# A change to a kernel

A Trainium2 kernel in Tile. Each change is traced through the code before it is run; then its result is given, and at the end why.

## The inputs

From the reference program:

~~~python
D_MODEL = 1024
BATCH = 1
SEQ = 256
DEPTH = 2
GRID_W = 64
CTX_LEN = 256
EPS = 1e-6
NEG_INF = -1e30
N_MOD = 6
D_FF = 4 * D_MODEL
ROPE_BASE = 10000.0
HY_WIDTH = D_MODEL // 2
HY_SHORT = 3
HY_EMB = 33
HY_BANDS = (HY_EMB - 1) // 2
HY_HIDDEN = 64
HY_TARGET = 1e-2
HY_FAST_PCT = 0.3
HY_SLOW_PCT = 1.5
HY_MIN_DECAY = -math.log(HY_TARGET) / HY_SLOW_PCT
HY_MAX_DECAY = -math.log(HY_TARGET) / HY_FAST_PCT
ATT_HEADS = 8
ATT_KV_HEADS = 2
ATT_GROUP = ATT_HEADS // ATT_KV_HEADS
HEAD_DIM = 64
ATT_WIDTH = ATT_HEADS * HEAD_DIM
KV_WIDTH = ATT_KV_HEADS * HEAD_DIM
WINDOW = 128
BLOCK = 128
EV_IN = 3 * HY_WIDTH + ATT_WIDTH + 2 * KV_WIDTH
EV_OUT = HY_WIDTH + ATT_WIDTH
RET_HEADS = 4
RET_DK = D_MODEL // RET_HEADS
RET_DV = 2 * RET_DK
RET_CHUNK = 128
RET_QK = RET_HEADS * RET_DK
RET_V = RET_HEADS * RET_DV
OD_IN = 2 * RET_QK + 3 * RET_V
OD_OUT = RET_V
N_EVEN = (DEPTH + 1) // 2
N_ODD = DEPTH // 2
kernel_name = 'hybrid_hyena_swa_retention_dit'
~~~

The reference program's inputs, by name, type and shape:

~~~text
x: float32 [1, 256, 1024]
c: float32 [1, 1024]
ctx: float32 [1, 256, 1024]
c_ctx: float32 [1024]
ada_w: float32 [2, 1024, 6144]
ada_b: float32 [2, 6144]
norm_mix_g: float32 [2, 1024]
norm_mlp_g: float32 [2, 1024]
mlp_w1: float32 [2, 1024, 4096]
mlp_w2: float32 [2, 4096, 1024]
ev_w_in: float32 [1, 1024, 2304]
ev_w_out: float32 [1, 1024, 1024]
hy_conv_w: float32 [1, 3, 1536]
hy_conv_b: float32 [1, 1536]
hy_w1: float32 [1, 33, 64]
hy_b1: float32 [1, 64]
hy_w2: float32 [1, 64, 64]
hy_b2: float32 [1, 64]
hy_w3: float32 [1, 64, 1024]
hy_freq: float32 [1, 64]
hy_decay: float32 [1, 2, 512]
hy_bias: float32 [1, 512]
attn_sink: float32 [1, 8]
od_w_in: float32 [1, 1024, 8192]
od_w_out: float32 [1, 2048, 1024]
ret_log_rate: float32 [1, 2, 4]
final_g: float32 [1024]
~~~

## The kernel

This version passes the check below. Parts that the changes do not touch are left out, as marked.

~~~python
import math
import numpy as np
import concourse.bass as bass
import concourse.tile as tile
from concourse import mybir
F32 = mybir.dt.float32
F32R = mybir.dt.float32r
BF16 = mybir.dt.bfloat16
AF = mybir.ActivationFunctionType
ALU = mybir.AluOpType
AX = mybir.AxisListType
P = 128
D = 1024
KT = 8
SEQ = 256
TOK = 512
D_FF = 4096
EPS = 1e-6
GRID_W = 64
HY = 512
NFREQ = 256
NEG = -1e30
TWO_PI = 2.0 * math.pi
MAGIC = 1.5 * 2.0**23
RET_HEADS = 4
PRIO = 400
NORM_PRIO = 700
START_PRIO = 2000
T2_MLP, T2_EVEN, T2_ODD = 8, 8, 6
EVEN_MORE = 1
SH_A, SC_A, G_A, SH_M, SC_M, G_M = range(6)
PAR = {}
# ... lines 33 to 40 left out
N_PAR = _n
CST = {}
# ... lines 43 to 46 left out
N_CST = _n
def unit_list():
    u = []
    def a(name, kts, c0):
        u.append((name, tuple(kts), tuple(range(c0, c0 + 128))))
    def b(name, cols, js=range(4)):
        for j in js:
            u.append((name, (2 * j, 2 * j + 1), tuple(cols)))
    def mlp(layer):
        def w1(g):
            if g == 0:
                b(f"w1_{layer}", range(512))
            for m in range(4 if g == 0 else 0, 8):
                a(f"w1_{layer}", range(8), g * 1024 + m * 128)
        def w2(g):
            for m in range(8):
                a(f"w2_{layer}", range(8 * g, 8 * g + 8), m * 128)
# ... lines 64 to 69 left out
    def qcols(t):
        return [*range(iq + 64 * t, iq + 64 * t + 64), *range(iq + 64 * (4 + t), iq + 64 * (4 + t) + 64)]
    b("ev_in", [*range(ik, ik + 128), *range(iv, iv + 128), *qcols(0), *qcols(1)])
    for t in (2, 3):
        u.append(("ev_in", tuple(range(8)), tuple(qcols(t))))
    for i in range(4):
        a("ev_in", range(8), 512 + 128 * i)
# ... lines 77 to 91 left out
    mlp(1)
    return u
def od_out_units(u, hd):
    for mp in range(4):
        u.append(("od_out", tuple(range(4 * hd, 4 * hd + 4)), tuple(range(256 * mp, 256 * mp + 256))))
class Build:
    def __init__(self, tc, I, out, dbg=None):
        self.tc, self.nc, self.I, self.out, self.dbg = tc, tc.nc, I, out, dbg
        nc = self.nc
        self.V, self.S, self.G, self.PE = nc.vector, nc.scalar, nc.gpsimd, nc.tensor
        self.queue = []
        self.n_units = len(unit_list())
        self.unit_made = 0
    def dump(self, name, ap):
        if self.dbg is not None and name in self.dbg:
            self.nc.sync.dma_start(self.dbg[name], ap)
    def mm(self, o, lhsT, rhs, start, stop):
        return self.PE.matmul(o, lhsT=lhsT, rhs=rhs, start=start, stop=stop)
    def mm3(self, o, lhs, rhs, first, last):
        (lh, ll), (rh, rl) = lhs, rhs
        self.mm(o, lh, rh, first, False)
        self.mm(o, lh, rl, False, False)
        self.last_mm = self.mm(o, ll, rh, False, last).ins
    def tt(self, o, a, b, op, eng=None):
        (eng or self.V).tensor_tensor(o, a, b, op=op)
    def lo(self, o, x, hi, eng=None):
        self.tt(o, x, hi.bitcast(F32), ALU.subtract, eng)
    def psm(self):
        return self.ps.tile([P, 512], F32, tag="m", name="psm", bufs=3)
    def psa(self):
        return self.ps.tile([P, 512], F32, tag="a", name="psa", bufs=3)
    def four(self):
        return [self.psm(), self.psm(), self.psm(), self.psa()]
    def psd(self):
        return self.ps.tile([P, 512], F32, tag="d", name="psd", bufs=1)
    def psn(self):
        return self.ps.tile([P, 512], F32, tag="n", name="psn", bufs=1)
    def t2(self, n=512):
        return self.tmp2.tile([P, n], F32, tag="t2", name="t2", bufs=self.n_t2)
    def nq(self):
        return self.tmp.tile([P, 512], F32, tag="nq", name="nq", bufs=4)
    def raw(self, src):
        t = self.wp.tile([P, 1024], F32, tag="raw", name="raw", bufs=5)
        self.last_dma = self.nc.sync.dma_start(t, src).ins
        return t
    def make_unit(self):
        with self.tc.high_priority(PRIO):
            src = self.raw(self.I["w"][self.unit_made])
            hi = self.wp.tile([P, 1024], F32R, tag="wh", name="wh", bufs=3)
            lo = self.wp.tile([P, 1024], F32R, tag="wl", name="wl", bufs=3)
            self.S.copy(hi, src)
            self.lo(lo, src, hi)
        self.unit_made += 1
        return hi, lo
    def unit(self, ahead=2):
        while len(self.queue) < ahead and self.unit_made < self.n_units:
            self.queue.append(self.make_unit())
        return self.queue.pop(0)
    def ada_mm(self, ps, kt, j, n, rhs):
        self.PE.matmul(
            ps[32 * j : 32 * j + 32, 0:n], lhsT=self.csil[:, kt, :], rhs=rhs,
            start=kt == 0, stop=kt == 7, tile_position=(0, 32 * j),
        )
    def ada_out(self, layer, ps, n, runs):
        sb = self.tmp.tile([P, n], F32, tag="ad", name="ad", bufs=1)
        self.S.copy(sb, ps[:, 0:n])
        yield 1
        nb = n // P
        ps2 = ps
        for b in range(nb):
            self.PE.transpose(ps2[:, P * b : P * b + P], sb[:, P * b : P * b + P], self.ident)
        src = ps2[:, 0:n].rearrange("p (b j x) -> p j b x", b=nb, j=4)
        for vec, kt, nk, f in runs:
            nj = nk // nb
            m = self.mod[layer][:, vec, kt : kt + nk]
            p0 = PAR[f"ada_b{layer}"][0] + 8 * vec + kt
            bias = self.par[:, p0 : p0 + nk].rearrange("p (j b) -> p j b", b=nb).unsqueeze(3).to_broadcast([P, nj, nb, 2])
            self.tt(m.rearrange("p (j b) i -> p j b i", b=nb), src[:, f // nb : f // nb + nj, :, 0:2], bias, ALU.add)
            if vec in (SC_A, SC_M):
                g0 = PAR[("mix_g" if vec == SC_A else "mlp_g") + str(layer)][0] + kt
                g = self.par[:, g0 : g0 + nk].unsqueeze(2).to_broadcast([P, nk, 2])
                self.V.scalar_tensor_tensor(m, m, 1.0, g, op0=ALU.add, op1=ALU.mult)
    def ada_first(self, fg):
        raws = []
        for c in range(4):
            if c == 2:
                self.queue.append(self.make_unit())
            raws.append(self.raw(self.I["ada0"][fg, c]))
            self.last_load = self.last_dma
        ps = self.psd() if fg % 2 == 0 else self.psa()
        for c in range(4):
            for h in range(2):
                for j in range(4):
                    self.ada_mm(ps, 2 * c + h, j, P, raws[c][:, 512 * h + P * j : 512 * h + P * j + P])
            if c < 3:
                yield 1
        for _ in self.ada_out(0, ps, P, [(SH_A, 2 * fg, 2, 0), (SC_A, 2 * fg, 2, 2)]):
            yield 1
        yield 1
    def ada(self, layer, *vecs):
        ps = self.psd()
        n = 256 * len(vecs)
        for kt in range(KT):
            raws = [self.raw(self.I["ada"][layer, v, kt]) for v in vecs]
            for j in range(4):
                c = j * n
                self.ada_mm(ps, kt, j, n, raws[c // 1024][:, c % 1024 : c % 1024 + n])
            if kt == KT - 1:
                for _ in self.ada_out(layer, ps, n, [(v, 0, 8, 8 * i) for i, v in enumerate(vecs)]):
                    pass
            yield
    def more(self, n=1):
        for _ in range(n):
            while self.adas:
                try:
                    next(self.adas[0])
                    break
                except StopIteration:
                    self.adas.pop(0)
    def all_adas(self):
        while self.adas:
            self.more()
    def square(self, kt, g):
        sq = self.nq()
        self.S.activation(sq[:, g], self.res[:, kt, g], AF.Square)
        return sq
    def sums(self, T, n):
        acc = self.nq()
        g = slice(0, T)
        first = self.square(0, g)
        for kt in range(1, n):
            sq = self.square(kt, g)
            self.tt(acc[:, g], (first if kt == 1 else acc)[:, g], sq[:, g], ALU.add)
        return acc
    def rstd(self, acc, n, g, psr):
        V = self.V
        N = g.stop - g.start
        nt = N // P
        for kt in range(n, KT - 1):
            sq = self.square(kt, g)
            self.tt(acc[:, g], acc[:, g], sq[:, g], ALU.add)
        parts = [acc] + ([self.square(KT - 1, g)] if n < KT else [])
        rs = self.inv_sqrt(self.rstd_sums(parts, g), nt, D)
        self.across(rs, nt, psr[:, g], self.nq())
        return psr[:, g]
    def rstd_sums(self, parts, g):
        nt = (g.stop - g.start) // P
        ps = self.psa()
        for i, x in enumerate(parts):
            for t in range(nt):
                ts = slice(g.start + t * P, g.start + t * P + P)
                self.mm(ps[:, 2 * t : 2 * t + 2], x[:, ts], self.ones[:, 0:2], i == 0 and t == 0, i == len(parts) - 1 and t == nt - 1)
        return ps[:, 0 : 2 * nt].rearrange("p (t x) -> p t x", x=2)[:, :, 0]
    def across(self, rs, n, ps, dg):
        dg = dg[:, : n * P]
        self.tt(
            dg.rearrange("p (t j) -> p t j", t=n),
            self.ident.unsqueeze(1).to_broadcast([P, n, P]),
            rs.unsqueeze(2).to_broadcast([P, n, P]), ALU.mult,
        )
        self.mm(ps, self.ones, dg, True, True)
    def inv_sqrt(self, x, n, count, eps=EPS):
        V = self.V
        v, r, a = (self.small.tile([P, 4], F32, tag=f"nw{i}", name="nw")[:, :n] for i in range(3))
        self.S.activation(r, x, AF.Sqrt, bias=self.eps if eps else 0.0, scale=1.0 / count)
        V.tensor_scalar(v, x, 1.0 / count, eps, op0=ALU.mult, op1=ALU.add)
        V.reciprocal(r, r)
        V.scalar_tensor_tensor(a, r, -0.5, r, op0=ALU.mult, op1=ALU.mult)
        self.tt(a, a, v, ALU.mult)
        V.scalar_tensor_tensor(r, a, 1.5, r, op0=ALU.add, op1=ALU.mult)
        return r
    def modulated(self, layer, sh, sc, psr, h, kt, g):
        mod = self.mod[layer]
        t = self.nq()
        hi, lo = h[kt]
        parts = []
        for i in range(2):
            s = slice(max(g.start, SEQ * i), min(g.stop, SEQ * i + SEQ))
            if s.start < s.stop:
                parts.append((s, mod[:, sc, kt, i : i + 1], mod[:, sh, kt, i : i + 1]))
        for s, a, b in parts:
            r = psr[:, s.start - g.start : s.stop - g.start]
            self.V.scalar_tensor_tensor(t[:, s], self.res[:, kt, s], a, r, op0=ALU.mult, op1=ALU.mult)
            self.S.activation(hi[:, s], t[:, s], AF.Identity, bias=b)
        for s, a, b in parts:
            self.last_v = self.V.scalar_tensor_tensor(lo[:, s], t[:, s], b, hi[:, s].bitcast(F32), op0=ALU.add, op1=ALU.subtract).ins
    def norm(self, layer, sh, sc, T, h):
        acc = self.sums(T, 5)
        lat, ctx = slice(0, SEQ), slice(SEQ, TOK)
        with self.tc.high_priority(NORM_PRIO):
            both = self.psn()
            psr = self.rstd(acc, 5, lat, both)
            mod = lambda r, kt, g: self.modulated(layer, sh, sc, r, h, kt, g)
            for kt in range(4):
                mod(psr, kt, lat)
            if T == TOK:
                psc = self.rstd(acc, 5, ctx, both)
                mod(psr, 4, lat)
                mod(psr, 5, lat)
                for kt in range(6):
                    mod(psc, kt, ctx)
                    if kt < 2:
                        mod(psr, 6 + kt, lat)
                mod(psc, 6, ctx)
                mod(psc, 7, ctx)
            else:
                for kt in range(4, 8):
                    mod(psr, kt, lat)
    def split(self, pool, tag, src, n):
        hi = pool.tile([P, n], F32R, tag=tag, name="hi")
        lo = pool.tile([P, n], F32R, tag=tag, name="lo")
        self.S.copy(hi, src)
        self.lo(lo, src, hi)
        return hi, lo
    def add_res(self, ps, layer, vec, m, g):
        for i in range(2):
            s = slice(max(g.start, SEQ * i), min(g.stop, SEQ * i + SEQ))
            if s.start < s.stop:
                r = self.res[:, m, s]
                self.V.scalar_tensor_tensor(r, ps[:, s], self.mod[layer][:, vec, m, i : i + 1], r, op0=ALU.mult, op1=ALU.add)
    def proj_split(self, h, T, lag=2):
        pss = self.four()
        us = {}
        def part(j, g, first, last):
            if j not in us:
                us[j] = self.unit()
            wh, wl = us[j]
            for x in range(2):
                kt = 2 * j + x
                for m in range(4):
                    c = x * 512 + m * 128
                    self.mm3(
                        pss[m][:, g], (wh[:, c : c + 128], wl[:, c : c + 128]), (h[kt][0][:, g], h[kt][1][:, g]),
                        first and x == 0, last and x == 1,
                    )
# ... lines 327 to 335 left out
        return pss
    def proj_k(self, h, pss, kts, first, last, u=None, x0=0, ms=range(4)):
        wh, wl = u or self.unit()
        for x, kt in enumerate(kts):
            for m in ms:
                c = (x + x0) * 512 + m * 128
                self.mm3(pss[m], (wh[:, c : c + 128], wl[:, c : c + 128]), h[kt], first and x == 0, last and x == len(kts) - 1)
    def proj_a(self, h, T, ps=None, u=None, g=None, first=True, last=True):
        ps = self.psm() if ps is None else ps
        wh, wl = u or self.unit()
        g = g or slice(0, T)
        for kt in range(8):
            c = kt * 128
            self.mm3(
                ps[:, g], (wh[:, c : c + 128], wl[:, c : c + 128]), (h[kt][0][:, g], h[kt][1][:, g]),
                first and kt == 0, last and kt == 7,
            )
        return ps
    def tail(self, h, T, layer, vec, ms):
        if T == SEQ:
            for m in ms:
                self.add_res(self.proj_a(h, T), layer, vec, m, slice(0, T))
            return
        us = [self.unit() for _ in ms]
        pss = [self.psm() for _ in ms]
        for i in range(2):
            g = slice(SEQ * i, SEQ * i + SEQ)
            for m, u, ps in zip(ms, us, pss):
                self.proj_a(h, T, ps, u, g)
                self.add_res(ps, layer, vec, m, g)
    def mlp(self, layer, T, spread=0):
        tc = self.tc
        with tc.tile_pool(name=f"mlp{layer}", bufs=1, reuse_waits="tile") as pool:
# ... lines 369 to 371 left out
            if layer == 1:
                with self.tc.issue_after(self.last_mm):
                    self.all_adas()
            hid = {}
            def evac(g, m, ps):
                if m == 0:
                    hid[g] = [
                        (pool.tile([P, 4 * T], F32R, tag="hh", name="hh", bufs=4), pool.tile([P, 4 * T], F32R, tag="hl", name="hl", bufs=4))
                        for _ in range(2)
                    ]
                hh, hl = hid[g][m // 4]
                sl = slice((m % 4) * T, (m % 4) * T + T)
                r = self.t2()
                self.S.activation(r[:, :T], ps[:, :T], AF.Relu)
                q = self.t2()
                self.tt(q[:, :T], r[:, :T], r[:, :T], ALU.mult)
                self.S.copy(hh[:, sl], q[:, :T])
                self.lo(hl[:, sl], q[:, :T], hh[:, sl])
            def w1(g):
                m0 = 0
                if g == 0:
                    for m, ps in enumerate(self.proj_split(h, T)):
                        evac(g, m, ps)
                    m0 = 4
                for m in range(m0, 8):
                    evac(g, m, self.proj_a(h, T))
                    self.more(spread)
            def w2(g):
                hs = []
                for kt in range(8):
                    hh, hl = hid[g][kt // 4]
                    sl = slice((kt % 4) * T, (kt % 4) * T + T)
                    hs.append((hh[:, sl], hl[:, sl]))
                for m in range(5 if g == 3 else 8):
                    self.add_res(self.proj_a(hs, T), layer, G_M, m, slice(0, T))
                if g == 3:
                    self.tail(hs, T, layer, G_M, (5, 6, 7))
# ... lines 409 to 413 left out
    def h_tiles(self, pool, T):
        h = []
        for i in range(2):
            hh = pool.tile([P, 4 * T], F32R, tag=f"hx{i}", name="hx")
            hl = pool.tile([P, 4 * T], F32R, tag=f"hy{i}", name="hy")
            h += [(hh[:, j * T : j * T + T], hl[:, j * T : j * T + T]) for j in range(4)]
        return h
    def sine(self, o, ps, n, par):
        V = self.V
        fr, b = par
        a = self.t2()[: 64, :n]
        k = self.t2()[: 64, :n]
        V.tensor_scalar(a, ps, b, fr, op0=ALU.add, op1=ALU.mult)
        yield
        V.tensor_scalar(k, a, 1.0 / TWO_PI, MAGIC, op0=ALU.mult, op1=ALU.add)
        yield
        V.tensor_scalar(k, k, MAGIC, None, op0=ALU.subtract)
        yield
        c1 = 6.28125
        c2 = float(np.float32(np.round((TWO_PI - c1) * 2**21) / 2**21))
        c3 = float(np.float32(TWO_PI - c1 - c2))
        for c in (c1, c2, c3):
            V.scalar_tensor_tensor(a, k, -c, a, op0=ALU.mult, op1=ALU.add)
            yield
        lim = 3.1415925
        V.tensor_scalar(a, a, lim, -lim, op0=ALU.min, op1=ALU.max)
        self.S.activation(o, a, AF.Sin)
    def filter_loads(self, pool):
        nc, I = self.nc, self.I
        self.hp = pool.tile([64, 384], F32, tag="c2", name="hyp")
        nc.sync.dma_start(self.hp, I["hyp"])
        row = pool.tile([1, 1536], F32, tag="pt", name="row")
        nc.sync.dma_start(row, I["hyrow"])
        for i in range(4):
            nc.sync.dma_start(self.res[:, 2 * i : 2 * i + 2], I["x"][:, 2 * i : 2 * i + 2])
        w3 = pool.tile([64, 1024], F32, tag="pt", name="w3")
        nc.sync.dma_start(w3, I["w3"])
        self.filter_in = w3, row
    def start(self, pool, h):
        tc, nc, V, S = self.tc, self.nc, self.V, self.S
        hp, (w3, row) = self.hp, self.filter_in
        everything = slice(0, TOK)
        engines = {mybir.EngineType.PE, mybir.EngineType.Activation, mybir.EngineType.DVE}
        b1, b2, fr = (self.par[:64, PAR["hy"][0] + i : PAR["hy"][0] + i + 1] for i in range(3))
        t0 = CST["tneg"][0]
        hid = pool.tile([64, 512], F32, tag="c2", name="hid")
        dexp = pool.tile([P, 2, 2, 512], F32, tag="zt", name="dexp")
        ht = pool.tile([P, 2, 2, 512], F32, tag="zt", name="ht")
        def steps(g, n=99):
            for _ in range(n):
                if next(g, 0) == 0:
                    break
        with tc.manual_schedule(engines=engines):
            sq = {}
            def square(kt):
                sq[kt] = self.t2()
                S.activation(sq[kt], self.res[:, kt], AF.Square)
            def add(a, b, eng=None):
                self.tt(sq[a], sq[a], sq.pop(b), ALU.add, eng)
            def table(f):
                S.activation(self.small.tile([P, 4], F32, tag="pre", name="pre")[:, 0:1], self.eps, f)
            table(AF.Silu)
            c0 = PAR["cc"][0]
            S.activation(self.csil[:, :, 0:2], self.par[:, c0 : c0 + 16].rearrange("p (k i) -> p k i", i=2), AF.Silu)
            table(AF.Sin)
            S.activation(row[:, 0:1024], row[:, 0:1024], AF.Abs)
            pm1 = self.psa()
            self.mm(pm1[:64, :256], hp[:, 0:64], hp[:, 64:320], True, True)
            square(0)
            square(1)
            dec = []
            for i in range(2):
                dec.append(self.psm())
                self.mm(dec[i], self.ones[0:1, :], row[:, 512 * i : 512 * i + 512], True, True)
            sine = self.sine(hid[:, 0:256], pm1[:64, :256], 256, (fr, b1))
            steps(sine, 6)
            square(2)
            steps(sine)
            add(0, 2)
            square(3)
            add(1, 3, self.G)
            pm2 = self.psa()
            self.mm(pm2[:64, :256], hp[:, 320:384], hid[:, 0:256], True, True)
            square(4)
            square(5)
            add(0, 4)
            add(1, 5, self.G)
            square(6)
            square(7)
            sine = self.sine(hid[:, 256:512], pm2[:64, :256], 256, (fr, b2))
            steps(sine, 2)
            add(0, 6)
            steps(sine, 2)
            add(0, 7)
            steps(sine, 2)
            add(0, 1)
            steps(sine)
            table(AF.Sqrt)
            ada = self.ada_first(0)
            steps(ada, 1)
            rs = self.rstd_sums([sq[0]], everything)
            rs = self.inv_sqrt(rs, 4, D)
            steps(ada, 1)
            psh = [self.psa(), self.psa()]
            for i in range(2):
                self.mm(psh[i], hid[:, 256:384], w3[:, 512 * i : 512 * i + 512], True, True)
            psr = self.psn()
            self.across(rs, 4, psr, self.t2())
            steps(ada, 1)
            def exps(t):
                for i in range(2):
                    S.activation(dexp[:, t, i], dec[i], AF.Exp, scale=self.cst[:, t0 + t : t0 + t + 1])
            def hts(t):
                for i in range(2):
                    self.tt(ht[:, t, i], psh[i], dexp[:, t, i], ALU.mult)
            exps(0)
            steps(ada, 1)
            exps(1)
            nxt = self.ada_first(1)
            steps(ada)
            for fg in range(4):
                ks = (2 * fg, 2 * fg + 1)
                ada = nxt
                for kt in ks:
                    self.modulated(0, SH_A, SC_A, psr, h, kt, everything)
                    if kt == 0:
                        hts(0)
                        pss = self.four()
                u = self.queue.pop(0)
                pk = lambda x, ms: self.proj_k(h, pss, ks[x : x + 1], fg == 0 and x == 0, fg == 3 and x == 1, u, x, ms)
                if fg < 3:
                    steps(ada, 1)
                pk(0, (0, 1))
                if fg < 3:
                    steps(ada, 1)
                pk(0, (2, 3))
                pk(1, (0,))
                if fg < 3:
                    steps(ada, 1)
                pk(1, (1, 2))
                if fg < 3:
                    steps(ada, 1)
                pk(1, (3,))
                if fg == 0:
                    psh = [self.psa(), self.psa()]
                    for i in range(2):
                        self.mm(psh[i], hid[:, 384:512], w3[:, 512 * i : 512 * i + 512], True, True)
                    hts(1)
                if fg < 3:
                    if fg < 2:
                        nxt = self.ada_first(fg + 2)
                    steps(ada)
        V.memset(ht[0:1, 0, 1, :], 0.0)
        self.ht = ht
        return pss
    def filter_norm(self, pool):
        nc, V, S, G = self.nc, self.V, self.S, self.G
        ht = self.ht
        acc = None
        for i in range(4):
            sq = self.t2()
            S.activation(sq, ht[:, i // 2, i % 2], AF.Square)
            if i:
                self.tt(acc, acc, sq, ALU.add, G)
            else:
                acc = sq
        rs = self.inv_sqrt(self.rstd_sums([acc], slice(0, 512)), 4, 1, 0.0)
        rn = pool.tile([P, 512], F32, tag="c2", name="rn")
        psr = self.psa()
        self.across(rs, 4, psr, self.t2())
        S.copy(rn, psr)
        bias = self.hybias = pool.tile([P, 512], F32, tag="c2", name="hybias")
        ps = self.psa()
        self.mm(ps, self.ones[0:1, :], self.filter_in[1][:, 1024:], True, True)
        S.copy(bias, ps)
        eo = self.eo = pool.tile([P, 2, 2, 512], F32, tag="zt", name="eo")
        self.tt(eo[:, 0], ht[:, :, 0], ht[:, :, 1], ALU.add)
        self.tt(eo[:, 1], ht[:, :, 0], ht[:, :, 1], ALU.subtract)
        self.rn = rn
    def filter(self, pool):
        nc, V, S = self.nc, self.V, self.S
        eo, rn, bias = self.eo, self.rn, self.hybias
        dft = self.dft_raw
        w0 = CST["wf"][0]
        self.hr = pool.tile([P, 2, 512], F32, tag="hr", name="hr")
        self.hi = pool.tile([P, 2, 512], F32, tag="hi", name="hi")
        self.hn = pool.tile([P, 512], F32, tag="hn", name="hn")
        def spec(o, tab, which, ft, real):
            ps = self.psa()
            for t in range(2):
                self.mm(ps, dft[:, tab, t, ft * 128 : ft * 128 + 128], eo[:, which, t], t == 0, t == 1)
            a = self.t2()
            self.tt(a, ps, rn, ALU.mult)
            if real:
                self.tt(a, a, bias, ALU.add)
            S.activation(o, a, AF.Copy, scale=self.cst[:, w0 + ft : w0 + ft + 1])
        for ft in range(2):
            spec(self.hr[:, ft], 0, 0, ft, True)
            spec(self.hi[:, ft], 1, 1, ft, False)
        V.memset(self.hi[0:1, 0, :], 0.0)
        spec(self.hn, 1, 0, 0, True)
        t = self.t2()
        S.copy(t[0:1, :], self.hn[0:1, :])
        S.copy(self.hn, self.hr[:, 0])
        S.copy(self.hn[0:1, :], t[0:1, :])
    def conv(self, ps, idx, u=None):
        w0, b0 = PAR["conv_w"][0], PAR["conv_b"][0]
        w = [self.par[:, w0 + 12 * j + idx : w0 + 12 * j + idx + 1] for j in range(3)]
        u = self.t2() if u is None else u
        self.S.activation(u, ps, AF.Identity, scale=w[1], bias=self.par[:, b0 + idx : b0 + idx + 1])
        pv = ps.rearrange("p (g t) -> p g t", g=2)
        uv = u.rearrange("p (g t) -> p g t", g=2)
        self.V.scalar_tensor_tensor(uv[:, :, 1:], pv[:, :, :-1], w[0], uv[:, :, 1:], op0=ALU.mult, op1=ALU.add)
        self.V.scalar_tensor_tensor(uv[:, :, :-1], pv[:, :, 1:], w[2], uv[:, :, :-1], op0=ALU.mult, op1=ALU.add)
        return u
    def rope2d(self, ps, pool):
        x = self.t2()
        self.S.copy(x, ps)
        sw = self.t2()
        lat = x[:, :SEQ]
        self.V.stream_shuffle(sw[:, :SEQ], lat, mask=[(i + 16) % 32 for i in range(32)])
        self.tt(sw[:, :SEQ], sw[:, :SEQ], self.rope[:, 1], ALU.mult)
        self.tt(lat, lat, self.rope[:, 0], ALU.mult)
        self.tt(lat, lat, sw[:, :SEQ], ALU.add)
        return self.split(pool, "c2", x, 512)
    def even(self):
        tc, nc, V, S, G, I = self.tc, self.nc, self.V, self.S, self.G, self.I
        with tc.tile_pool(name="even", bufs=1, reuse_waits="tile") as pool0:
            class Sized:
                bufs = {"c2": 10, "zt": 2, "x0": 1, "y": 4, "pt": 2}
                def tile(self, shape, dt, tag, name):
                    return pool0.tile(shape, dt, tag=tag, name=name, bufs=self.bufs.get(tag, 1))
            pool = Sized()
            self.tmp2, self.n_t2 = pool0, T2_EVEN
            self.rope = pool.tile([P, 2, SEQ], F32, tag="rope", name="rope")
            self.mask = pool.tile([P, 2, P], BF16, tag="mask", name="mask")
            self.identb = pool.tile([P, P], BF16, tag="identb", name="identb")
            self.dft_raw = pool.tile([P, 3, 2, 256], F32, tag="x0", name="dftraw")
            hy = [pool.tile([P, 2048], F32R, tag="y", name="hy") for _ in range(4)]
# ... lines 653 to 658 left out
            with tc.issue_after(self.last_load):
                nc.sync.dma_start(self.dft_raw, I["dft"])
                nc.sync.dma_start(self.rope, I["rope2"])
                mask_f = self.t2(256)
                nc.sync.dma_start(mask_f, I["mask2"])
            self.filter_norm(pool)
            self.filter(pool)
            V.tensor_copy(self.mask, mask_f.rearrange("p (a b) -> p a b", a=2))
            V.tensor_copy(self.identb, self.ident)
            pk, pv, pq0, pq1 = pss
            k = self.rope2d(pk, pool)
            q = [self.rope2d(pq0, pool)]
            vsb = self.t2()
            S.copy(vsb, pv)
            vz = [pool.tile([P, 4, P], F32R, tag=f"v{x}", name="v") for x in range(2)]
# ... lines 674 to 678 left out
            self.lo(vz[1], pvt3, vz[0])
            q.append(self.rope2d(pq1, pool))
            dft = []
            for tab in range(3):
                th = pool.tile([P, 2, 256], F32R, tag=f"dh{tab}", name="dh")
                tl = pool.tile([P, 2, 256], F32R, tag=f"dl{tab}", name="dl")
                S.copy(th, self.dft_raw[:, tab])
                self.lo(tl, self.dft_raw[:, tab], th)
                dft.append((th, tl))
            zt = [pool.tile([P, 4, 512], F32R, tag="zt", name="zt") for _ in range(2)]
            x1 = {}
            x0 = None
            def item(n):
                nonlocal x0
                if n < 2:
                    q.append(self.rope2d(self.proj_a(h, TOK), pool))
                elif n < 10:
                    i = (n - 2) // 2
# ... lines 697 to 699 left out
                    z = self.conv(self.proj_a(h, TOK), 8 + i)
                    self.tt(z, x1.pop(i), z, ALU.mult)
                    pz = self.psm()
                    for t in range(4):
# ... lines 704 to 708 left out
                else:
                    if x0 is None:
                        x0 = pool.tile([P, 4, 512], F32, tag="x0", name="x0")
                    self.conv(self.proj_a(h, TOK), n - 10, x0[:, n - 10])
            cat = [None] * 8
            heads = [self.attention(pool, t, u, k, vz, cat) for t in range(4) for u in range(2)]
            n_item = 0
            def items(n):
                nonlocal n_item
                for _ in range(n):
                    if n_item < 14:
                        item(n_item)
                        n_item += 1
                        self.more(EVEN_MORE)
            self.adas = [self.ada(0, G_A, SH_M), self.ada(0, SC_M, G_M)]
            self.qs = q
            next(heads[0])
            items(1)
            for n in range(8):
                next(heads[n])
                items(1)
                if n < 7:
                    next(heads[n + 1])
                if n % 4 != 3:
                    items(1)
                next(heads[n])
            items(14)
            S.activation(self.small.tile([P, 4], F32, tag="pre", name="pre"), self.last_sm, AF.Sqrt)
            Y = {}
            for g in range(2):
                yh = pool.tile([P, 2, 2, 512], F32R, tag="y", name="yh")
                yl = pool.tile([P, 2, 2, 512], F32R, tag="y", name="yl")
                Y[g] = (yh, yl)
                for ft in range(2):
                    fs = slice(ft * 128, ft * 128 + 128)
                    zz = []
                    for tab in range(2):
                        ps = self.psa()
                        for t in range(2):
                            self.mm3(ps, (dft[tab][0][:, t, fs], dft[tab][1][:, t, fs]), (zt[0][:, 2 * g + t], zt[1][:, 2 * g + t]), t == 0, t == 1)
                        zz.append(ps)
                    zr, zi = zz
                    hr, hi = self.hr[:, ft], self.hi[:, ft]
                    hr2 = hr if ft else self.hn
                    for ri, (a1, b1, a2, b2, op) in enumerate(((zr, hr, zi, hi, ALU.subtract), (zr, hi, zi, hr2, ALU.add))):
                        a, b = self.t2(), self.t2()
                        self.tt(a, a1, b1, ALU.mult)
                        self.tt(b, a2, b2, ALU.mult)
# ... lines 757 to 763 left out
            ch = pool.tile([P, 4, 512], F32R, tag="zt", name="ch")
            cl = pool.tile([P, 4, 512], F32R, tag="zt", name="cl")
            for ct in range(4):
                ps = self.psa()
                cs = slice(ct * P, ct * P + P)
                for g in range(2):
                    n = 0
                    for ft in range(2):
                        for ri in range(2):
# ... lines 773 to 777 left out
                            n += 1
                u = self.t2()
                self.tt(u, ps, x0[:, ct], ALU.mult)
                S.copy(ch[:, ct], u)
# ... lines 782 to 789 left out
    def attention(self, pool, t, u, k, vz, cat):
        V, S, G = self.V, self.S, self.G
# ... lines 792 to 798 left out
        mx, sm, nm, es = (self.small.tile([P, 4], F32, tag=f"at{i}", name="at") for i in range(4))
        e = []
        for x in range(3):
            ps = self.psa()
            if x < 2:
                self.mm3(ps, (qh[:, x * P : x * P + P], ql[:, x * P : x * P + P]), (kh, kl), True, False)
                kb = (1 - x) * P
                self.mm(ps[:, kb : kb + P], self.identb, self.mask[:, x], False, True)
                V.reduce_max(mx[:, x : x + 1], ps, axis=AX.X)
            else:
                for c in range(2):
                    o = SEQ + c * P
                    self.mm3(ps[:, c * SEQ : c * SEQ + SEQ], (qh[:, o : o + P], ql[:, o : o + P]), (kh[:, SEQ:], kl[:, SEQ:]), True, True)
                V.reduce_max(mx[:, 2:4], ps.rearrange("p (c k) -> p c k", c=2), axis=AX.X)
            xs = slice(x, x + 1) if x < 2 else slice(2, 4)
            V.tensor_scalar(nm[:, xs], mx[:, xs], -0.125, nsink, op0=ALU.mult, op1=ALU.min)
            p = self.t2()
            for c in range(2 if x == 2 else 1):
                cs = slice(c * SEQ, c * SEQ + SEQ) if x == 2 else slice(0, 512)
                S.activation(p[:, cs], ps[:, cs], AF.Exp, bias=nm[:, x + c : x + c + 1], scale=0.125, accum_out=sm[:, x + c : x + c + 1])
            e.append(p)
        S.activation(es, nm, AF.Exp, bias=sink, scale=1.0)
        self.tt(sm, sm, es, ALU.add)
        V.reciprocal(sm, sm)
        self.last_sm = sm
        for x in range(3):
            for c in range(2 if x == 2 else 1):
                pc = e[x][:, c * SEQ : c * SEQ + SEQ] if x == 2 else e[x]
                V.tensor_scalar(pc, pc, sm[:, x + c : x + c + 1], None, op0=ALU.mult)
        yield
        pth = pool.tile([P, 6, SEQ], F32R, tag="pt", name="pth")
        ptl = pool.tile([P, 6, SEQ], F32R, tag="pt", name="ptl")
        for x in range(3):
            p = e[x]
            pt = self.psm()
            if x < 2:
                for kt in range(4):
                    self.PE.transpose(pt[:, kt * P : kt * P + P], p[:, kt * P : kt * P + P], self.ident)
                src = pt.rearrange("p (k c) -> p k c", k=4)
                dst = slice(0, 4), slice(x * P, x * P + P)
            else:
                for c in range(2):
                    for kt in range(2):
                        self.PE.transpose(pt[:, kt * SEQ + c * P : kt * SEQ + c * P + P], p[:, c * SEQ + kt * P : c * SEQ + kt * P + P], self.ident)
                src = pt.rearrange("p (k c) -> p k c", k=2)
                dst = slice(4, 6), slice(0, SEQ)
            S.copy(pth[:, dst[0], dst[1]], src)
            self.lo(ptl[:, dst[0], dst[1]], src, pth[:, dst[0], dst[1]])
        yield
        psv = self.psn()
        vh, vl = vz
        for kt in range(4):
# ... lines 851 to 853 left out
        if u == 0:
            cat[4 + t] = tuple(pool.tile([P, 512], F32R, tag="c2", name="cat") for _ in range(2))
        hi, lo = cat[4 + t]
        S.copy(hi[rows], psv[rows])
        self.lo(lo[rows], psv[rows], hi[rows])
        yield
    def odd(self):
        tc, nc, V, S, G, I = self.tc, self.nc, self.V, self.S, self.G, self.I
        with tc.tile_pool(name="odd", bufs=1, reuse_waits="tile") as pool:
            self.tmp2, self.n_t2 = pool, T2_ODD
            h = self.h_tiles(pool, TOK)
            rope = pool.tile([P, 6, SEQ], F32, tag="rope", name="rope1")
            nc.sync.dma_start(rope, I["rope1"])
            diff = pool.tile([P, 2, 512], F32, tag="diff", name="diff")
            nc.sync.dma_start(diff, I["diff"])
            tri = pool.tile([P, 2, P], F32, tag="tri", name="tri")
            nc.sync.dma_start(tri, I["tri"])
            lg = pool.tile([P, 8], F32, tag="lg", name="lg")
            r0 = PAR["rate"][0]
            self.norm(1, SH_A, SC_A, TOK, h)
            S.activation(lg, self.par[:, r0 : r0 + 8], AF.Exp)
            V.tensor_scalar(lg, lg, -1.0, None, op0=ALU.mult)
            def rot(dst, x, c, s, sign):
                pc = self.t2().rearrange("p (a b) -> p a b", a=2)
                pn = self.t2().rearrange("p (a b) -> p a b", a=2)
                cb = rope[:, c].unsqueeze(1).to_broadcast([P, 2, SEQ])
                sb = rope[:, s].unsqueeze(1).to_broadcast([P, 2, SEQ])
                self.tt(pc, x, cb, ALU.mult)
                self.tt(pn, x, sb, ALU.mult)
                for d, sg in zip(dst, sign):
                    a, b = (ALU.subtract, ALU.add) if sg > 0 else (ALU.add, ALU.subtract)
                    self.tt(d[:, 0], pc[:, 0], pn[:, 1], a)
                    self.tt(d[:, 1], pc[:, 1], pn[:, 0], b)
            def heads_qk(hd):
                pq, pl, pc = (x.rearrange("p (a b) -> p a b", a=2) for x in self.proj_qk(h, hd == 0))
                qh = pool.tile([P, 2, 2, SEQ], F32R, tag="qh", name="qh")
                ql = pool.tile([P, 2, 2, SEQ], F32R, tag="ql", name="ql")
                k = [
                    (pool.tile([P, 2, TOK], F32R, tag=f"kh{d}", name="kh"), pool.tile([P, 2, TOK], F32R, tag=f"kl{d}", name="kl"))
                    for d in range(2)
                ]
                pair = lambda: self.t2().rearrange("p (a b) -> p a b", a=2)
                def put(hi, lo, x):
                    S.copy(hi, x)
                    self.lo(lo, x, hi)
# ... lines 899 to 911 left out
            def values():
# ... lines 913 to 921 left out
                vh = pool.tile([P, 4, 512], F32R, tag="vh", name="vh")
                vl = pool.tile([P, 4, 512], F32R, tag="vl", name="vl")
# ... lines 924 to 927 left out
            def scores(hd, q, k):
                out = []
                for d in range(2):
                    E = self.t2()
                    S.activation(E, diff[:, d], AF.Exp, scale=lg[:, 4 * d + hd : 4 * d + hd + 1])
                    ms = slice(0, P) if d == 0 else slice(384, 512)
                    self.tt(E[:, ms], E[:, ms], tri[:, d], ALU.mult)
                    pa, pb = self.psa(), self.psa()
                    if d == 0:
                        blocks = [(pa, 0, 0, (0, 256), 0), (pa, 256, 1, (128, 256), 0), (pb, 0, 2, (0, 256), 256), (pb, 256, 3, (0, 256), 128)]
                    else:
                        blocks = [(pa, 0, 0, (0, 128), 384), (pa, 128, 1, (0, 256), 256), (pb, 0, 2, (0, 256), 128), (pb, 256, 3, (0, 256), 0)]
                    sh = pool.tile([P, 896], F32R, tag=f"sh{d}", name="sh")
                    sl = pool.tile([P, 896], F32R, tag=f"sl{d}", name="sl")
                    for half in range(2):
                        s = self.t2()
                        for ps, c, kt, (q0, q1), e0 in blocks[2 * half : 2 * half + 2]:
                            n = q1 - q0
# ... lines 946 to 953 left out
                        self.lo(sl[:, hs], s[:, : hs.stop - hs.start], sh[:, hs])
                    out.append((sh, sl))
                return out
            def gates():
                sg = pool.tile([P, 2, 2, 512], F32, tag="sg", name="sg")
# ... lines 959 to 975 left out
            def outs(s, v, sg):
                for t in range(2):
                    ss = self.small.tile([P, 4], F32, tag="ss", name="ss")[:, :2]
                    pso = []
                    for d in range(2):
                        ps = self.psn() if t and d else self.psa()
                        pso.append(ps)
                        bl = place[d][t]
                        for n, (kt, c) in enumerate(bl):
                            self.mm3(ps, (s[d][0][:, c : c + P], s[d][1][:, c : c + P]), (v[0][:, kt], v[1][:, kt]), n == 0, n == len(bl) - 1)
                        junk = self.t2()
                        S.activation(junk, ps, AF.Square, accum_out=ss[:, d : d + 1])
                    r = self.inv_sqrt(ss, 2, 512)
# ... lines 989 to 991 left out
            def yt(sg):
                yh = pool.tile([P, 4, SEQ], F32R, tag="yh", name="yth", bufs=2)
                yl = pool.tile([P, 4, SEQ], F32R, tag="yl", name="ytl", bufs=2)
                for t in range(2):
                    ps = self.psa()
                    for b in range(4):
                        self.PE.transpose(ps[:, b * P : b * P + P], sg[:, 0, t, b * P : b * P + P], self.ident)
                    src = ps.rearrange("p (b c) -> p b c", b=4)
                    ts = slice(t * P, t * P + P)
                    S.copy(yh[:, :, ts], src)
                    self.lo(yl[:, :, ts], src, yh[:, :, ts])
                return yh, yl
            def od_out(y):
                for mp in range(4):
                    wh, wl = self.unit()
                    ps = self.psa()
                    for x in range(2):
                        for b in range(4):
                            c = b * 256 + x * 128
                            self.mm3(ps[:, x * SEQ : x * SEQ + SEQ], (wh[:, c : c + 128], wl[:, c : c + 128]), (y[0][:, b], y[1][:, b]), b == 0, b == 3)
                    for x in range(2):
                        m = 2 * mp + x
                        r = self.res[:, m, :SEQ]
                        V.scalar_tensor_tensor(r, ps[:, x * SEQ : x * SEQ + SEQ], self.mod[1][:, G_A, m, 0:1], r, op0=ALU.mult, op1=ALU.add)
# ... lines 1016 to 1056 left out
    def run(self, stop=None):
        tc, nc, V, S, G, I = self.tc, self.nc, self.V, self.S, self.G, self.I
        from contextlib import ExitStack
        with ExitStack() as es:
            self.keep = es.enter_context(tc.tile_pool(name="keep", bufs=1))
            self.small = es.enter_context(tc.tile_pool(name="small", bufs=2))
            self.tmp = es.enter_context(tc.tile_pool(name="tmp", bufs=1))
            self.wp = es.enter_context(tc.tile_pool(name="wp", bufs=3))
            self.ps = es.enter_context(tc.tile_pool(name="ps", bufs=4, space=bass.MemoryType.PSUM))
# ... lines 1066 to 1068 left out
            self.par = keep.tile([P, N_PAR], F32, tag="par", name="par")
            nc.sync.dma_start(self.par, I["par"])
            self.cst = keep.tile([P, N_CST], F32, tag="cst", name="cst")
            nc.sync.dma_start(self.cst, I["cst"])
            self.ident = self.cst[:, CST["ident"][0] : CST["ident"][1]]
            self.res = keep.tile([P, KT, TOK], F32, tag="res", name="res")
            self.ones = keep.tile([P, P], F32, tag="ones", name="ones")
            V.memset(self.ones, 1.0)
            self.eps = keep.tile([P, 1], F32, tag="eps", name="eps")
            V.memset(self.eps, EPS)
            self.csil = keep.tile([P, KT, 32], F32, tag="csil", name="csil")
            V.memset(self.csil, 0.0)
            self.nsink = keep.tile([P, 8], F32, tag="nsink", name="nsink")
            s0 = PAR["sink"][0]
            V.tensor_scalar(self.nsink, self.par[:, s0 : s0 + 8], -1.0, None, op0=ALU.mult)
            self.mod = [keep.tile([P, 6, KT, 2], F32, tag=f"mod{i}", name="mod") for i in range(2)]
# ... lines 1085 to 1100 left out
    def final(self):
        lat = slice(0, SEQ)
        psr = self.rstd(self.sums(SEQ, 6), 6, lat, self.psn())
        f0 = PAR["fin_g"][0]
        for kt in range(KT):
            t = self.nq()
            self.V.scalar_tensor_tensor(t[:, lat], self.res[:, kt, lat], self.par[:, f0 + kt : f0 + kt + 1], psr, op0=ALU.mult, op1=ALU.mult)
            self.nc.sync.dma_start(self.out[:, kt], t[:, lat])
# ... lines 1109 to 1111 left out
    cst = np.zeros((P, N_CST), f4)
# ... lines 1113 to 1127 left out
    tt = (np.arange(256, dtype=f4) / f4(256))[:, None]
# ... lines 1129 to 1151 left out
def arrange(a):
    f = {}
    def feat(v):
        return np.asarray(v).reshape(-1, P).T
# ... lines 1156 to 1162 left out
    def put(name, v):
        par[:, PAR[name][0] : PAR[name][1]] = v
# ... lines 1165 to 1172 left out
    put("sink", np.tile(a["attn_sink"], (P, 1)))
    put("rate", np.tile(a["ret_log_rate"][0].reshape(1, 8), (P, 1)))
# ... lines 1175 to 1205 left out
def kernel(**inputs):
# ... lines 1207 to 1210 left out
    I = {
        n: nc.dram_tensor(f"in_{n}", v.shape, mybir.dt.from_np(v.dtype), kind="ExternalInput").ap()
        for n, v in arrays.items()
    }
    out = nc.dram_tensor("out", (P, KT, SEQ), F32, kind="ExternalOutput").ap()
# ... lines 1216 to 1221 left out
~~~

## The check

Each version is built for the chip and then run in the instruction-level simulator with its race detector on. The run must end, and the outputs must be finite and agree with the reference within bounds. A version can fail by a data race, a semaphore race, a deadlock, NaN or inf, wrong values, a read of memory that it has not written, or a refusal by the build. The simulator fills memory that was never written with NaN and refuses most reads of bytes that still belong to an earlier tile. Tile gives a tile its slot at its first write; tiles of one tag take their slots in the order in which the code first writes them, while other ready work may be reordered; a deadlock over slots is found when the kernel is built.

## Change 1, to the kernel above

~~~diff
--- before.py
+++ after.py
@@ -134,14 +134,17 @@
         t = self.wp.tile([P, 1024], F32, tag="raw", name="raw", bufs=5)
         self.last_dma = self.nc.sync.dma_start(t, src).ins
         return t
-    def make_unit(self):
+    def unit_raw(self):
+        src = self.raw(self.I["w"][self.unit_made])
+        self.unit_made += 1
+        return src
+    def make_unit(self, src=None):
         with self.tc.high_priority(PRIO):
-            src = self.raw(self.I["w"][self.unit_made])
+            src = src or self.unit_raw()
             hi = self.wp.tile([P, 1024], F32R, tag="wh", name="wh", bufs=3)
             lo = self.wp.tile([P, 1024], F32R, tag="wl", name="wl", bufs=3)
             self.S.copy(hi, src)
             self.lo(lo, src, hi)
-        self.unit_made += 1
         return hi, lo
     def unit(self, ahead=2):
         while len(self.queue) < ahead and self.unit_made < self.n_units:
@@ -175,7 +178,7 @@
         raws = []
         for c in range(4):
             if c == 2:
-                self.queue.append(self.make_unit())
+                self.first_raw = self.unit_raw()
             raws.append(self.raw(self.I["ada0"][fg, c]))
             self.last_load = self.last_dma
         ps = self.psd() if fg % 2 == 0 else self.psa()
@@ -514,55 +517,50 @@
             rs = self.rstd_sums([sq[0]], everything)
             rs = self.inv_sqrt(rs, 4, D)
             steps(ada, 1)
-            psh = [self.psa(), self.psa()]
-            for i in range(2):
-                self.mm(psh[i], hid[:, 256:384], w3[:, 512 * i : 512 * i + 512], True, True)
+            def hts(t):
+                psh = [self.psa(), self.psa()]
+                for i in range(2):
+                    self.mm(psh[i], hid[:, 256 + P * t : 384 + P * t], w3[:, 512 * i : 512 * i + 512], True, True)
+                for i in range(2):
+                    S.activation(dexp[:, t, i], dec[i], AF.Exp, scale=self.cst[:, t0 + t : t0 + t + 1])
+                yield
+                for i in range(2):
+                    self.tt(ht[:, t, i], psh[i], dexp[:, t, i], ALU.mult)
+            turn = hts(0)
+            next(turn)
+            steps(ada, 1)
             psr = self.psn()
             self.across(rs, 4, psr, self.t2())
+            u = self.make_unit(self.first_raw)
             steps(ada, 1)
-            def exps(t):
-                for i in range(2):
-                    S.activation(dexp[:, t, i], dec[i], AF.Exp, scale=self.cst[:, t0 + t : t0 + t + 1])
-            def hts(t):
-                for i in range(2):
-                    self.tt(ht[:, t, i], psh[i], dexp[:, t, i], ALU.mult)
-            exps(0)
-            steps(ada, 1)
-            exps(1)
             nxt = self.ada_first(1)
             steps(ada)
+            steps(turn)
             for fg in range(4):
                 ks = (2 * fg, 2 * fg + 1)
                 ada = nxt
                 for kt in ks:
                     self.modulated(0, SH_A, SC_A, psr, h, kt, everything)
                     if kt == 0:
-                        hts(0)
                         pss = self.four()
-                u = self.queue.pop(0)
                 pk = lambda x, ms: self.proj_k(h, pss, ks[x : x + 1], fg == 0 and x == 0, fg == 3 and x == 1, u, x, ms)
-                if fg < 3:
-                    steps(ada, 1)
                 pk(0, (0, 1))
                 if fg < 3:
-                    steps(ada, 1)
+                    steps(ada, 2)
                 pk(0, (2, 3))
-                pk(1, (0,))
                 if fg < 3:
-                    steps(ada, 1)
-                pk(1, (1, 2))
+                    v = self.make_unit(self.first_raw)
+                pk(1, (0, 1))
                 if fg < 3:
-                    steps(ada, 1)
-                pk(1, (3,))
-                if fg == 0:
-                    psh = [self.psa(), self.psa()]
-                    for i in range(2):
-                        self.mm(psh[i], hid[:, 384:512], w3[:, 512 * i : 512 * i + 512], True, True)
-                    hts(1)
-                if fg < 3:
+                    steps(ada, 2)
                     if fg < 2:
                         nxt = self.ada_first(fg + 2)
+                pk(1, (2, 3))
+                if fg < 3:
                     steps(ada)
+                    u = v
+                if fg == 0:
+                    steps(hts(1))
         V.memset(ht[0:1, 0, 1, :], 0.0)
         self.ht = ht
         return pss
~~~

### Trace

1. The diff, hunk by hunk.
- `unit_raw`/`make_unit`: the DMA and the `unit_made` increment move into `unit_raw`; `make_unit(src=None)` gains `src = src or self.unit_raw()`. Tags "raw" (5), "wh", "wl" (3 each).
- `ada_first`: at `c == 2` only the raw load is issued and stored in `self.first_raw`; nothing goes onto `self.queue`.
- `start`, before the loop: `hts(t)` becomes a generator holding the `psh` matmuls, the Exps from `dec` and the multiplies into `ht`; `u` is made from `first_raw`. PSUM tags "a" (3), "m" (3), "d" (1), "n" (1).
- `start`, loop: new `steps` counts, `v = make_unit(first_raw)`, `u = v`, and `steps(hts(1))` at the end of `fg == 0`.

2. Does each `make_unit(self.first_raw)` see the right raw? `ada_first` yields after c = 0, 1, 2, once through `ada_out`, and once at the end. All five loads sit before the first yield. `ada_first(0)` is stepped right after creation, so `first_raw` is unit 0 when `u` is made. `nxt = ada_first(1)` does not run until `steps(ada, 2)` in fg 0, which precedes `v = make_unit(...)`, so `v` is unit 1. fg 1 gives unit 2 and fg 2 gives unit 3. `u = v` comes after `pk(1, (2, 3))`. `unit_made` ends at 4 with an empty queue, so `unit()` resumes at index 4.

3. `src or self.unit_raw()` evaluates the truth of a tile handle. The Trainium skill does not say how a handle evaluates as a truth value. If it were false, extra units would be loaded and the indices would shift. This point stays open and the verdict does not rest on it.

4. Do the "raw" slots suffice? One `ada_first` holds four ada raws plus the unit raw, five of five. In fg 0, `steps(ada, 2)` writes the five raws of `ada_first(1)`. The previous five must be released. Their readers are the `ada_mm` calls of `ada_first(0)`, finished by the third step, and the copy and `lo` of `u`. All are earlier in the code. The same holds in fg 1 and 2: `v` is made and c = 2, 3 are consumed by the second `steps(ada, 2)` before the next generator starts. For "wh"/"wl", at most `u` and `v` are live, two of three.

5. Is the stale `steps` helper right for `hts`? The bare `yield` returns None, and `None == 0` is false, so `steps` continues. The next call exhausts the generator and returns 0. `steps(turn)` therefore runs the two multiplies for t = 0, and `steps(hts(1))` runs the whole body. The column slices are 256:384 for t = 0 and 384:512 for t = 1, matching the removed lines.

6. Tag "a" before the loop, in order of first write: `pm1`, `pm2`, the `rstd_sums` tile, `psh[0]`, `psh[1]`. `pm1` and `pm2` are last read by the first `tensor_scalar` of `sine`, and the sums tile by `inv_sqrt`. All of these precede the `psh` matmuls. `ada_first(0)` uses `psd`. `steps(turn)` releases both `psh` before the loop. In fg 0, `pss[3]` takes one slot and `ada_first(1)` (`psa`, fg odd) another. That tile is released by the adds in the final `steps(ada)`, before `hts(1)` asks for two. One plus two is three, which fits.

7. Tag "m", three slots. `dec.append(self.psm())` runs twice, and both tiles are written by the early matmuls from `row`. They hold two slots until their last reader. In the passing code `exps(0)` and `exps(1)` both run before the loop, so `dec` is free before `self.four()` is written. After the change the readers are `S.activation(dexp[:, t, i], dec[i], AF.Exp, ...)` inside `hts(t)`. For t = 1 they are traced only at `if fg == 0: steps(hts(1))`, the end of the first trip.

8. Do `pss[0..2]` get slots in time? `four()` returns three `psm` tiles and one `psa`. `pk(0, (0, 1))` first writes `pss[0]`, which takes the third "m" slot. It then writes `pss[1]`, which needs `dec[0]` or `dec[1]` released, and `pk(0, (2, 3))` needs the other for `pss[2]`. `pss[0]` cannot give up its slot: it accumulates until `fg == 3 and x == 1` and is returned. So the matmuls into `pss[1]` wait for the Exp of `hts(1)` on ScalarE.

9. Can that Exp run early? By data alone it needs only `dec[i]`, `cst` and `dexp`. But the block is `with tc.manual_schedule(engines=engines)` with PE, Activation and DVE named, and the hand-placed `steps` and `table` calls show the code relies on its written order there. The exact rule of `manual_schedule` is not printed; the forecast reads it as keeping traced order per engine. The Trainium skill, "PSUM — Partial Sum Buffer", states that the ScalarE and VectorE queues are strict FIFO and that matmuls start and complete in program order.

10. The ScalarE order in fg 0 after the modulations: `S.copy(hi, src)` for `v`, then `self.S.copy(sb, ps[:, 0:n])` in `ada_out` of `ada_first(1)`, then the two Exps of `hts(1)`. The steps confirm it: the first `steps(ada, 2)` covers c = 0, 1; the second covers c = 2, then c = 3 with the copy and its yield. That copy reads `ps`, so it waits for all `ada_mm` of `ada_first(1)`. Those matmuls are traced after `pk(0, (0, 1))` on TensorE.

11. The cycle. The matmul into `pss[1]` waits for a "m" slot. The slot waits for the Exp reading `dec` in `hts(1)`. The Exp stands behind `S.copy(sb, ps)` on ScalarE. That copy waits for `ada_mm` on TensorE, which stands behind the blocked matmul. No timing breaks it while the order is fixed, and a deadlock over slots is found at build.

12. Remaining places. `dexp` and `ht` share "zt" with two slots, unchanged, and `ht[:, 1]` is written before the `memset` and `filter_norm`. Each `mod[0]` slice for fg + 1 is written by the final `steps(ada)` of trip fg, before `modulated` reads it. The start and stop flags in `pk` are unchanged, each `pss[m]` has its own bank. Operands of the moved Exp and multiply are the same kinds as before: ScalarE reads PSUM, VectorE takes one PSUM input. No tile is added. `unit_list` and `proj_split` are partly left out and not guessed at.

13. Weighing. The unit order, the "raw", "a" and "d" counts close. The open point of step 3 is only possible. The "m" count of five live tiles wanted in three slots is certain under the manual order and is met when the kernel is built, before any value is computed. One escape would be a scheduler free to hoist the Exps inside the manual block. The forecast is a deadlock over the "m" slots.

Verdict before the run: it deadlocks (chance of passing: 6 in 100).

### Result

The version deadlocked.

~~~text
DeadlockException: Deadlock detected!
Tile psm_257 (needed by I-270, InstMatmult from kernel.py::109) is waiting for a slot of tag 'm' of pool 'ps' (bufs=3); all of that tag's slots are held by psm_123, psm_125, psm_256.
Tile raw_374 (needed by I-375, InstDMACopy from kernel.py::135) is waiting for a slot of tag 'raw' (without tag= or offset=, a tile's tag is its name) of pool 'wp' (bufs=5); all of that tag's slots are held by raw_273, raw_275, raw_279, raw_281, raw_372.
If the tiles on a line above must be live at the same time, raise bufs= for their tag or give some of them another tag.
  line 1214, in kernel: with tile.TileContext(nc, schedule_with_timeline_sim=True) as tc:
~~~

## Trying a fix

Steps 7 to 11 found it. psm_123 and psm_125 are the two `dec` tiles, psm_256 is `pss[0]`, and psm_257 is `pss[1]`. The raw_374 line follows from the blocked TensorE. All reads of `dec` must precede the loop; `hts(0)` can issue them.

~~~diff
--- before.py
+++ after.py
@@ -523,5 +523,6 @@
                     self.mm(psh[i], hid[:, 256 + P * t : 384 + P * t], w3[:, 512 * i : 512 * i + 512], True, True)
                 for i in range(2):
-                    S.activation(dexp[:, t, i], dec[i], AF.Exp, scale=self.cst[:, t0 + t : t0 + t + 1])
+                    for s in range(2 if t == 0 else 0):
+                        S.activation(dexp[:, s, i], dec[i], AF.Exp, scale=self.cst[:, t0 + s : t0 + s + 1])
                 yield
                 for i in range(2):
~~~

All four Exps now come before the loop, so both `dec` slots are free before `pss[1]` and `pss[2]` are written. `dexp` already has room for both halves, and no tile is added. Tag "a" still peaks at `pss[3]` plus two `psh`, three of three. The five raws turn over once TensorE moves. The remaining risk is a second order or slot fault behind the first, likely only in the left-out lines around `start`. Chance of passing: 90 in 100.

The patched version passed the check.

The run confirms that the slots of tag "m" no longer block the build and that the outputs agree; the patched version was not run on a chip. The patch cures the fault. It gives up one part of the change: the Exps for t = 1 no longer stand at the end of `fg == 0`. "All reads of `dec` must precede the loop" is too strong: they could also stand in the loop, before `pk(0, (0, 1))`.

## Why change 1 failed

The slot rule comes from the message: a tile waits while all slots of its tag are held. The Trainium skill, "PSUM — Partial Sum Buffer", states that ScalarE is strict FIFO and that matmuls keep program order. That the Exps of `hts(1)` are given to ScalarE behind the copy comes from the written order under `manual_schedule`, whose rule is not printed. The kernel before the change was protected by `exps(0)` and `exps(1)`, which read both `dec` tiles before the first write of `pss`.

On a chip. The build stops while the instructions are being ordered, so no program exists and nothing reaches a chip.

The trace in hindsight. The forecast was right. Steps 7 and 8 found the held slots, and steps 10 and 11 closed the cycle. Step 4 is false in one count: the `ada_mm` calls of `ada_first(0)` are not "finished by the third step"; those for `c == 3` are traced in the fourth. Its conclusion holds, since the patched version keeps the same "raw" lines and passed.

Step 9 rested on a guess, the unprinted rule of `manual_schedule`; the deadlock shows that the Exps were not hoisted. The doubt of step 3 is settled for this check: the patched version keeps `src = src or self.unit_raw()`. The run showed no second fault.

To carry over. When a change moves the last reader of a tile later, in PSUM or in SBUF, recount the live tiles of that tag against `bufs` at each first write that the reader now follows. Then check, above all in a hand-ordered block, whether the releasing reader stands behind work that needs the waiting write or something queued after that write on its engine, as the `ada_mm` calls are here.
